# A change to a kernel

A Trainium2 kernel in raw Bass. Each change is traced through the code before it is run; then its result is given, and at the end why.

## The inputs

From the reference program:

~~~python
D_MODEL = 1024
BATCH = 1
SEQ = 256
DEPTH = 2
N_MIXERS = 2
POOL_WINDOWS = (2, 4, 8, 16)
N_POOL_GROUPS = len(POOL_WINDOWS)
POOL_GROUP_DIM = D_MODEL // N_POOL_GROUPS
HEAD_DIM = 64
N_HEADS = D_MODEL // HEAD_DIM
DIL_CONFIGS = ((128, 1), (512, 4), (2048, 16))
N_DIL_GROUPS = len(DIL_CONFIGS)
ATTN_WIDTH = N_HEADS * HEAD_DIM
QKV_WIDTH = N_DIL_GROUPS * 3 * ATTN_WIDTH
D_FF = 2816
MACARON_WEIGHT = 0.5
ALPHA = (2.0 * DEPTH) ** 0.25
BETA = (8.0 * DEPTH) ** -0.25
LN_EPS = 1e-5
MASK_VALUE = -1e30
CTX_LEN = 256
GRID_W = 64
EPS = 1e-6
N_MOD = 9
FNET_GROUPS = 4
FNET_GROUP_DIM = 128
FNET_DIM = FNET_GROUPS * FNET_GROUP_DIM
NA_HEADS = 8
NA_HEAD_DIM = 64
NA_DIM = NA_HEADS * NA_HEAD_DIM
NA_KH = 8
NA_KW = 16
AB_IN_DIM = FNET_DIM + 3 * NA_DIM
AB_OUT_DIM = FNET_DIM + NA_DIM
MLA_HEADS = 8
MLA_NOPE = 128
MLA_ROPE = 64
MLA_V = 128
MLA_Q_RANK = 384
MLA_KV_RANK = 128
MLA_IN_DIM = MLA_Q_RANK + MLA_KV_RANK + MLA_ROPE
ROPE_BASE = 10000.0
Q_BLOCK = 128
def setup_inputs(seed=0):
    out = dict(first_inputs(seed))
    for name, value in second_inputs(seed + 1).items():
        if name != "x":
            out[name + "_2"] = value
    return out
def setup_inputs(seed=0):
    import zlib
    import numpy as np
    out = dict(_drawn_inputs(seed))
    spreads = {}
    factors = {'norm_g_2': 8.0,
     'ab_rpb_2': 8.0,
     'mla_g_q_2': 8.0,
     'mla_g_kv_2': 24.094,
     'final_g_2': 7.884}
    for name, (base, spread) in spreads.items():
        noise = np.random.default_rng([zlib.crc32(name.encode()), seed]).standard_normal(out[name].shape)
        drawn = base * np.exp(spread * noise) if base else spread * noise
        out[name] = jnp.asarray(drawn.astype(out[name].dtype))
    for name, factor in factors.items():
        out[name] = (out[name] * factor).astype(out[name].dtype)
    return out
~~~

## The kernel

This version passes the check below. Parts that the changes do not touch are left out, as marked.

~~~python
from contextlib import ExitStack
import numpy as np
import concourse.bass as bass
from concourse import mybir
F32 = mybir.dt.float32
F32R = mybir.dt.float32r
ALU = mybir.AluOpType
ACT = mybir.ActivationFunctionType
AX_X = mybir.AxisListType.X
P = 128
S = 256
D = 1024
DC = D // P
F = 2816
FC = F // P
DEPTH = 2
ALPHA = (2.0 * DEPTH) ** 0.25
LN_EPS = 1e-5
# ... lines 19 to 29 left out
GRID_W = 64
GRID_H = S // GRID_W
RPB_H, RPB_W = 15, 31
UNIT = 2048
RAW_SLOTS = 4
# ... lines 35 to 40 stand in the diff
        return self
    activation = tensor_tensor = tensor_scalar = scalar_tensor_tensor = tensor_copy = op
# ... lines 43 to 47 left out
    def wait_ge(self, sem, n):
        if sem is not None and self.seen.get(sem.name, 0) < n:
            self.seen[sem.name] = n
            self.e.wait_ge(sem, n)
# ... lines 52 to 58 left out
    def mark(self, name, *events, by=1):
        self.count[name] = self.count.get(name, 0) + by
        for event in events:
            self.value[event] = (name, self.count[name])
        return self.sem.get(name), by
    def at(self, *event):
        if not self.wet:
            return None, 0
        name, n = self.value[event]
        return self.sem[name], n
class Attention:
    def __init__(self, k, tag, items, begin, keys, bufs, groups, alone=(7,)):
        self.tag, self.items, self.begin, self.keys, self.groups = tag, items, begin, keys, groups
# ... lines 72 to 76 left out
        at = (2 * i + j) % 8
        return self.k.m["soft"][:, what, at:at + 1]
    def diagonal(self, i, j):
        at = (2 * i + j) % 4
# ... lines 81 to 108 left out
    def gain(self, name, i):
        c = self.col[name] + i
        return self.m["cols"][:, c:c + 1]
    def ps(self, *key):
        return self.m["banks"][self.use[key]]
    def tok(self):
        return self.m["tmp"][:, :].rearrange("p (s t d) -> p s t d", s=2, t=2)
    def tmp_chunks(self):
        return self.m["tmp"][:, :].rearrange("p (d t) -> p d t", d=DC)
# ... lines 118 to 150 left out
        tmp, work, lat, const = self.m["tmp"], self.m["work"], self.m["latent"], self.m["const"]
        hi, lo = (lat[:, i * 768:(i + 1) * 768].rearrange("p (c t) -> p c t", c=3) for i in range(2))
# ... lines 153 to 166 left out
class Pe:
    def __init__(self, k, e):
        self.k, self.m, self.q, self.mark, self.at = k, k.m, Line(e), k.marks.mark, k.marks.at
# ... lines 170 to 174 left out
        self.norming = None
    def bank(self, *key, alone=None):
        b = alone
        if b is None:
            b = self.ring.pop(0)
            self.ring.append(b)
        if not self.k.marks.wet:
            self.k.use[key] = b
        if b in self.user:
            self.q.wait_ge(*self.at("free", self.user[b]))
        self.user[b] = key
        return self.m["banks"][b]
    def take(self, src, parts=None):
# ... lines 188 to 198 left out
    def mm(self, out, lhs, rhs, start=True, stop=True, *events):
        done = self.q.e.matmul(out, lhs, rhs, start=start, stop=stop)
        if events:
            done.then_inc(*self.mark("product", *events))
# ... lines 203 to 206 left out
    def transpose(self, out, in_, *events):
        n = in_.shape[0]
        done = self.q.e.transpose(out, in_, self.m["ident"][0:n, 0:n])
        if events:
            done.then_inc(*self.mark("product", *events))
    def accumulate(self, hi, lo, out, n_k, x, events, order=None, midway=None):
        for i, c in enumerate(order or range(n_k)):
            if i == n_k // 2 and midway:
                midway()
            x_c = x(c)
            for j, o in enumerate(out):
                w = min(P, hi.shape[2] - j * P)
                self.mm3(o[0:w], (hi[:, c, j * P:j * P + w], lo[:, c, j * P:j * P + w]), x_c,
                         i == 0, i == n_k - 1, *(events[j] if i == n_k - 1 else ()))
    def inputs(self, epoch, t0, n):
        hi, lo = self.m["in_hi"], self.m["in_lo"]
        def chunk(c):
            for s in range(t0 // S, (t0 + n) // S):
# ... lines 225 to 231 stand in the diff
            unit, hi, lo = self.take(view[:, :, c0:c0 + width])
            keys = [(*tag, c0 // P + i) for i in range((width + P - 1) // P)]
# ... lines 234 to 246 stand in the diff
                        midway=self.advance)
        events = [[("full", keys[0])], [("full", keys[1]), ("used", unit)]]
        self.accumulate(hi, lo, [b[:, S:2 * S] for b in banks], DC, self.inputs(epoch, S, S), events)
    def advance(self):
# ... lines 251 to 254 left out
        self.norming = (name, step + 1) if step < 2 else None
    def mean(self, name, s, total):
        ps = self.bank("mean", name, s)
        self.q.wait_ge(*self.at("ones"))
        self.q.wait_ge(*self.at("total", name, s))
        self.mm(ps[:, 0:S], self.m["mean_w"][:, :], total, True, True, ("full", ("mean", name, s)))
# ... lines 261 to 264 left out
        layer, n, half = self.halves.pop(0)
# ... lines 266 to 291 left out
        ps = self.bank("cols")
# ... lines 293 to 295 left out
    def ffn(self, i, epoch, out_norm, both_norm=None):
# ... lines 297 to 302 left out
        for g, (first, last) in enumerate(self.k.groups(n)):
# ... lines 304 to 324 left out
            streams = n == 2 * S and last == FC
            for d0 in range(0, DC - 2 if streams else DC, 2):
                keys = [("down", i, g, d0), ("down", i, g, d0 + 1)]
                banks = [self.bank(*key) for key in keys]
                for f0, f1 in parts:
                    unit, hi, lo = self.take(down[:, f0:f1, d0 * P:d0 * P + 2 * P])
                    if i == 3 and d0 == 0 and f1 == last:
                        self.mean("ctx", 1, self.m["tmp"][:, S:2 * S])
                    for d in range(2):
                        events = ([("full", keys[d])] if f1 == last else []) + ([("used", unit)] if d else [])
                        for f in range(f0, f1):
                            self.q.wait_ge(*self.at("h", i, f))
                            self.mm3(banks[d][:, 0:n],
# ... lines 338 to 351 stand in the diff
        units = [self.take(down[:, f0:f1, (DC - 2) * P:]) for f0, f1 in parts]
        for s in BOTH:
            keys = [("down", i, g, DC - 2, s), ("down", i, g, DC - 1, s)]
            banks = [self.bank(*key) for key in keys]
            for (f0, f1), (unit, hi, lo) in zip(parts, units):
# ... lines 357 to 364 left out
                if s == 1 and f0 == first:
                    self.norming = (both_norm, 0)
                    self.advance()
        self.advance()
    def first_products(self, gate, up):
# ... lines 370 to 378 stand in the diff
        self.mean("lat", 0, self.m["tmp"][:, 0:S])
# ... lines 380 to 392 stand in the diff
        self.project(("pool_in",), a["pool_w_in"][0], D, self.inputs(epoch, 0, S), S, backwards=True)
        unit, hi, lo = self.take(a["pool_w_group"][0].rearrange("g (c p) e -> p (g c) e", p=P))
        for e in reversed(range(DC)):
# ... lines 396 to 398 left out
            for c in (2 * g, 2 * g + 1):
                events = [("full", ("pool_y", e))] + ([("used", unit)] if e == 0 else [])
                self.mm3(ps[:, 0:S], (hi[:, c, j:j + P], lo[:, c, j:j + P]), (h_hi[:, c, :], h_lo[:, c, :]),
                         c % 2 == 0, c % 2 == 1, *(events if c % 2 else ()))
# ... lines 403 to 410 stand in the diff
            if step < len(items):
                scores(items[step], self.bank("scores", tag, step), ("full", ("scores", tag, step)))
# ... lines 413 to 452 left out
        rows = self.m["tmp"][:, 0:2048].rearrange("p (t n) -> p t n", t=n_tiles)
# ... lines 454 to 458 left out
                               *([("full", ("rows", tag, c))] if t == n_tiles - 1 else ()))
    def value_rows(self, tag, w_dram, x, n_tiles):
        n_k, n = w_dram.shape[0] // P, w_dram.shape[1]
        view = w_dram.rearrange("(k p) n -> p k n", p=P)
        width = min(UNIT // n_k, 512, n)
        for c0 in range(0, n, width):
# ... lines 465 to 472 left out
                    events = [("full", ("v", *tag, c0, t))] + ([("used", unit)] if t == n_tiles - 1 else [])
                    self.mm(ps[:, 0:width], xl[:, tok], hi[:, c, :], False, c == n_k - 1,
                            *(events if c == n_k - 1 else ()))
    def dilated_mixer(self, epoch):
# ... lines 477 to 501 left out
        for hq in range(HEADS // 4):
            for g in range(DIL_GROUPS):
                for which in range(3):
                    c0 = (g * 3 + which) * D + hq * quad
                    if which < 2:
                        self.project(("qk", hq, g, which), w_qkv[:, c0:c0 + quad], quad, x, S)
                    else:
                        self.value_rows(("dil", hq, g), w_qkv[:, c0:c0 + quad], x, 2)
                    self.attend_slot(att, slot, scores, values)
                    slot += 1
# ... lines 512 to 519 stand in the diff
        x = self.inputs(epoch, 0, n)
        uT, qT, kT, v = self.k.na_buffers()
# ... lines 522 to 547 left out
        for place, (name, i, c0) in enumerate(self.k.na_units()):
# ... lines 549 to 607 left out
        unit, hi, lo = self.take(view[:, :, D - 2 * P:])
# ... lines 609 to 619 left out
        ps = self.bank("sum", name)
# ... lines 621 to 624 left out
    def mla_mixer(self, epoch):
# ... lines 626 to 637 left out
        ps = self.bank("kr")
        self.mm(ps[:, 0:n], b["dup"], b["kr"][0:ROPE, :], True, True, ("full", ("kr",)))
        ps = self.bank("kr_turned")
# ... lines 641 to 659 left out
        unit, hi, lo = self.take(a["mla_w_uk_2"][0].rearrange("(k p) n -> p k n", p=P))
# ... lines 661 to 677 left out
            h = item[1]
            return [b["v"][:, c, h * P:(h + 1) * P] for c in range(4)]
# ... lines 680 to 686 stand in the diff
            ps = self.bank("out", d)
            x = self.m["x"][:, d, 0:S]
            self.transpose(ps[:, 0:P], x[:, 0:P])
            self.transpose(ps[:, P:2 * P], x[:, P:2 * P], ("full", ("out", d)))
# ... lines 691 to 705 stand in the diff
        self.fourier_na_mixer("rA")
        self.ffn(5, "rB", None, "rC")
# ... lines 708 to 711 left out
class Act:
    def __init__(self, k, e):
        self.k, self.m, self.q, self.mark, self.at = k, k.m, Line(e), k.marks.mark, k.marks.at
        self.taken = self.split = self.place = 0
        self.norming = None
        self.tmp_free, self.stat_free, self.h_free, self.in_free = [], [], [], []
        self.chunk_free = {}
        self.x = {}
    def free(self, events):
        for event in events:
            self.q.wait_ge(*self.at(*event))
    def take(self, ahead=SPLIT_SLOTS):
# ... lines 724 to 737 left out
        name, layer, i, shift, step = self.norming
# ... lines 739 to 748 left out
        self.norming = (name, layer, i, shift, step + 1) if step < 2 else None
    def root(self, name, s, t0, n=S, silu_next=False):
        v, y = (self.m["stat"][:, i, t0:t0 + n] for i in range(2))
        self.q.wait_ge(*self.at("variance", name, s))
        self.q.e.activation(y, v, ACT.Ln).then_inc(*self.mark("log", ("log", name, s)))
        self.q.wait_ge(*self.at("log", name, s))
        self.q.e.activation(y, y, ACT.Exp, scale=-0.5).then_inc(*self.mark("root", ("rough_root", name, s)))
        if silu_next:
            self.q.e.preload_act_table_set("silu_and_others")
    def rms_chunks(self, name, layer, shift, s, chunks):
        tmp, tok = self.k.tmp_chunks(), slice(s * S, s * S + S)
        for d in chunks:
# ... lines 761 to 763 left out
            self.q.e.activation(self.m["in_hi"][:, d, tok], tmp[:, d, tok], ACT.Identity, bias=sh).then_inc(
                *self.mark("in_hi", ("in_hi", name, d, s)))
    def feed_norm(self, name, d, streams):
# ... lines 767 to 771 left out
        self.q.e.activation(self.k.tmp_chunks()[:, d, t0:t0 + n], self.m["x"][:, d, t0:t0 + n],
                            ACT.Square).then_inc(
            *self.mark("squared", *(("x_square", name, d, s) for s in streams)))
    def residual(self, events, norm, d, streams):
        for s, event in zip(streams, events):
# ... lines 777 to 782 stand in the diff
        for d in range(DC):
            self.x[s, d] = ("x", name, d)
            if s == 0:
                self.q.wait_ge(*self.at("x", name, d))
                self.q.e.activation(self.m["in_hi"][:, d, 0:S], self.m["x"][:, d, 0:S], ACT.Copy).then_inc(
                    *self.mark("in_hi", ("in_hi", name, d, 0)))
        self.tmp_free = self.tmp_free + [("full", ("ctx" if s else "x", DC - 1))]
    def columns(self):
        ps, cols = self.k.ps("cols"), self.m["cols"]
# ... lines 792 to 795 left out
        c0 = self.k.col["c_2"]
# ... lines 797 to 799 left out
        self.stat_free = [("full", ("cols",))]
    def ffn(self, i, out_norm, streams=(0,), both=None):
# ... lines 802 to 804 left out
        for g, (first, last) in enumerate(self.k.groups(n)):
            for f0 in range(first, last, 2):
# ... lines 807 to 819 left out
                for f in (f0, f0 + 1):
# ... lines 821 to 827 left out
                    self.q.e.activation(h_hi[:, f - first, :], h32, ACT.Copy).then_inc(
# ... lines 829 to 836 left out
            by_stream = n == 2 * S and last == FC
            for d0 in range(0, DC - 2 if by_stream else DC, 2):
                for f0, f1 in parts:
# ... lines 840 to 848 stand in the diff
                self.take(SPLIT_SLOTS - 1)
# ... lines 850 to 857 left out
        self.chunk_free = {}
# ... lines 859 to 867 left out
    def first_products(self):
        self.take(2)
        self.layer_norm("ln5", 5, split=False, meanwhile=lambda: self.take(1), feed="lat")
        self.root("lat", 0, 0, silu_next=True)
        self.rms_chunks("r40", 0, 0, 0, range(DC))
# ... lines 873 to 907 stand in the diff
            self.chunk_free = {}
    def project(self, n_out, evacuate, backwards=False):
        width = min(2 * P, n_out)
        for c0 in sorted(range(0, n_out, width), reverse=backwards):
            self.take(SPLIT_SLOTS)
            for j in range((width + P - 1) // P):
                evacuate(c0 // P + j)
    def pool_mixer(self):
# ... lines 916 to 918 left out
        def keep(d):
            self.q.wait_ge(*self.at("full", ("pool_in", d)))
            self.free(self.tmp_free)
            self.q.e.activation(padded[:, d, pad:pad + S], self.k.ps("pool_in", d)[:, 0:S], ACT.Copy).then_inc(
                *self.mark("pool_u", ("free", ("pool_in", d))))
            if d % 2:
                g = d // 2
                stat = self.m["stat"][:, g % 2, :].rearrange("p (d t) -> p d t", d=2)
                self.q.wait_ge(*self.at("mixed32", g))
                self.free(self.h_free)
                self.q.e.activation(h_hi[:, 2 * g:2 * g + 2, :], stat, ACT.Copy).then_inc(
                    *self.mark("mixed_hi", ("mixed_hi", g)))
        self.project(D, keep, backwards=True)
        self.in_free = [("full", ("pool_in", 1))]
        self.take()
        for e in reversed(range(DC)):
# ... lines 935 to 938 left out
            self.q.e.activation(t, self.k.ps("pool_y", e)[:, 0:S], ACT.Copy,
                                scale=self.k.gain("pool_scale", e)).then_inc(
                *self.mark("pool_y", ("free", ("pool_y", e))))
            self.q.wait_ge(*self.at("free", ("pool_y", e)))
# ... lines 943 to 949 stand in the diff
        buf, exps = self.k.attention_buffers()
        for step in range(len(items) + 3):
            if step < len(items):
                n = keys(items[step])
                p = exps[step % 3][:, 0:n]
                src = p if biased(items[step]) else self.k.ps("scores", tag, step)[:, 0:n]
                neg, total = (m["soft"][:, i, step % 4:step % 4 + 1] for i in (1, 2))
# ... lines 957 to 959 left out
                self.q.e.activation(p, src, ACT.Exp, bias=neg, scale=scale, accum_out=total).then_inc(
# ... lines 961 to 996 left out
            self.q.e.activation(self.m["in_hi"][:, chunk0 + c, 0:n], self.k.ps("rows", tag, c)[:, 0:n],
                                ACT.Copy).then_inc(*self.mark("in_hi", ("in_hi", name, chunk0 + c, 0)))
        self.tmp_free = [("full", ("rows", tag, n_chunks - 1))]
    def value_rows(self, tag, k_rows, n, n_tiles, dst):
        width = min(UNIT // (k_rows // P), 512, n)
        for c0 in range(0, n, width):
# ... lines 1003 to 1009 left out
    def dilated_mixer(self):
# ... lines 1011 to 1015 left out
            self.q.e.activation(self.m["in_hi"][:, chunk, tok], self.k.ps("attended", "dil", chunk)[:, 0:S],
                                ACT.Copy).then_inc(*self.mark("in_hi", ("in_hi", "dil_rows", chunk, 1)))
        slot = -9
        for hq in range(HEADS // 4):
            qT, kT, v = self.k.dilated_buffers(hq)
            for g in range(DIL_GROUPS):
                self.h_free = entry_free if hq < 2 else [("full", ("scores", "dil", 4 * hq - 5, 1))]
                for which, dst, factor in ((0, qT, HEAD ** -0.5), (1, kT, 1.0)):
                    def keep(c, key=("qk", hq, g, which), dst=dst, factor=factor, g=g):
                        self.q.wait_ge(*self.at("full", (*key, c)))
                        self.free(self.h_free)
                        self.q.e.activation(dst[:, g, c, :], self.k.ps(*key, c)[:, 0:S], ACT.Copy,
                                            scale=factor).then_inc(*self.mark("kept", ("free", (*key, c))))
# ... lines 1029 to 1037 left out
        self.tmp_free = self.h_free = [("values", "dil", 15)]
        def add(d):
# ... lines 1040 to 1043 left out
            self.free([self.x[0, d - 2]] if d > 1 else [])
            self.free(self.stat_free)
# ... lines 1046 to 1051 stand in the diff
    def fourier_na_mixer(self):
        n = 2 * S
# ... lines 1054 to 1056 left out
        def attended(c):
            self.free(self.in_free)
            self.q.e.activation(self.m["in_hi"][:, 4 + c, 0:n], self.k.ps("attended", "na", c)[:, 0:n],
                                ACT.Copy).then_inc(*self.mark("in_hi", ("in_hi", "na_rows", 4 + c, 0)))
# ... lines 1061 to 1091 left out
            self.q.e.activation(self.m["in_hi"][:, g, 0:n], self.k.ps("four", g)[:, 0:n], ACT.Copy).then_inc(
                *self.mark("in_hi", ("in_hi", "na_rows", g, 0)))
# ... lines 1094 to 1097 left out
        self.tmp_free = [("full", ("four", 3))]
# ... lines 1099 to 1117 left out
        squares = self.m["work"][:, 7680:12288]
        def keep(key, dst, ps, sem, event):
            self.q.wait_ge(*self.at("full", key))
            self.q.e.activation(dst, ps, ACT.Copy).then_inc(*self.mark(sem, ("free", key), event))
# ... lines 1122 to 1144 left out
        key = ("mla_kr", 0)
# ... lines 1146 to 1171 left out
        self.tmp_free = [("full", ("v", "mla", 512, 3)), ("latent_lo", "kv", 0)]
# ... lines 1173 to 1180 left out
        self.root(name, 0, 0, silu_next=True)
        self.rms_chunks(name, layer, shift, 0, range(DC))
        self.stat_free = self.tmp_free = [("in", name, DC - 1, 0)]
# ... lines 1184 to 1214 left out
class Dve:
    def __init__(self, k, e):
        self.k, self.m, self.q, self.mark, self.at = k, k.m, Line(e), k.marks.mark, k.marks.at
# ... lines 1218 to 1221 left out
        self.norming = None
        self.tmp_free, self.stat_free, self.h_free, self.in_free = [], [], [], []
        self.x = {}
    def free(self, events):
        for event in events:
            self.q.wait_ge(*self.at(*event))
    def take(self, ahead=SPLIT_SLOTS):
# ... lines 1229 to 1267 left out
        layer, n, half = self.halves.pop(0)
# ... lines 1269 to 1278 left out
        name, layer, i, shift, scale, step = self.norming
# ... lines 1280 to 1293 left out
        self.norming = (name, layer, i, shift, scale, step + 1) if step < 2 else None
# ... lines 1295 to 1299 left out
        self.q.e.scalar_tensor_tensor(self.m["gain"][:, :, :], self.m["mod"][:, layer, scale * DC:scale * DC + DC, :],
                                      1.0, norm_g, ALU.add, ALU.mult).then_inc(*self.mark("gain", ("gain", name)))
    def variance(self, name, s, key, factor, eps, t0, n=S):
        v = self.m["stat"][:, 0, t0:t0 + n]
        self.q.wait_ge(*self.at("full", key))
        self.free(self.stat_free)
        self.q.e.tensor_scalar(v, self.k.ps(*key)[:, 0:n], factor, eps, ALU.mult, ALU.add).then_inc(
            *self.mark("variance", ("variance", name, s), ("free", key)))
    def newton(self, name, s, t0, n=S):
# ... lines 1309 to 1315 left out
        self.q.e.scalar_tensor_tensor(y, t, 1.5, y, ALU.add, ALU.mult).then_inc(
            *self.mark("newton", ("root", name, s)))
    def rms_chunks(self, name, norm, layer, shift, s, chunks):
        tmp, tok = self.k.tmp_chunks(), slice(s * S, s * S + S)
        y = self.m["stat"][:, 1, tok]
        chunks = list(chunks)
        for i, d in enumerate(chunks):
            g = self.m["gain"][:, d, s:s + 1]
            self.q.wait_ge(*self.at("root", norm, s))
            self.q.wait_ge(*self.at("gain", norm))
            self.q.wait_ge(*self.at("full", ("mean", norm, s)))
            self.q.e.scalar_tensor_tensor(tmp[:, d, tok], self.m["x"][:, d, tok], g, y, ALU.mult, ALU.mult).then_inc(
# ... lines 1328 to 1331 left out
    def rms_low(self, name, layer, shift, s, d):
        o, hi, lo = (v[:, d, s * S:s * S + S] for v in (self.k.tmp_chunks(), self.m["in_hi"], self.m["in_lo"]))
        sh = self.m["mod"][:, layer, shift * DC + d, s:s + 1]
        self.q.wait_ge(*self.at("in_hi", name, d, s))
        self.free(self.in_free)
        self.q.e.scalar_tensor_tensor(lo, o, sh, hi.bitcast(F32), ALU.add, ALU.subtract).then_inc(
            *self.mark("in_lo", ("in", name, d, s)))
    def feed_norm(self, name, d, streams):
# ... lines 1340 to 1353 stand in the diff
        if d == 0:
            return
        total = tmp[:, 0, t0:t0 + n]
        for s in streams:
            self.q.wait_ge(*self.at("x_square", name, d, s))
            self.q.wait_ge(*self.at("sum", name, d - 1, s) if d > 1 else self.at("x_square", name, 0, s))
        events = [("sum", name, d, s) for s in streams]
        if d == DC - 1:
            events += [("total", name, s) for s in streams]
# ... lines 1363 to 1373 stand in the diff
        self.q.wait_ge(*self.at("mod", layer, 2 * slot + 1))
        for s in streams:
# ... lines 1376 to 1380 left out
            self.q.e.scalar_tensor_tensor(x, p, gate, x, ALU.mult, ALU.add).then_inc(*self.mark("x_added", *events))
# ... lines 1382 to 1384 left out
    def setup(self):
        m = self.m
        self.q.e.memset(m["ones"][:, :], 1.0).then_inc(*self.mark("filled"))
        self.q.e.memset(m["mean_w"][:, :], 1.0 / D).then_inc(*self.mark("filled", ("ones",)))
# ... lines 1389 to 1400 left out
        self.tmp_free = self.tmp_free + [("full", (key, DC - 1))]
    def first_low(self, d):
        x, hi, lo = (self.m[n][:, d, 0:S] for n in ("x", "in_hi", "in_lo"))
        self.q.wait_ge(*self.at("in_hi", "x0", d, 0))
        self.q.e.tensor_tensor(lo, x, hi.bitcast(F32), ALU.subtract).then_inc(*self.mark("in_lo", ("in", "x0", d, 0)))
    def ffn(self, i, out_norm, streams=(0,), gated=None, both=None):
# ... lines 1407 to 1409 left out
        for g, (first, last) in enumerate(self.k.groups(n)):
# ... lines 1411 to 1481 left out
    def first_products(self):
# ... lines 1483 to 1485 left out
        self.variance("lat", 0, ("mean", "lat", 0), 1.0, RMS_EPS, 0)
        self.newton("lat", 0, 0)
        self.rms_chunks("r40", "lat", 0, 0, 0, range(DC))
# ... lines 1489 to 1540 stand in the diff
            self.take()
            for j in range((width + P - 1) // P):
                if evacuate:
                    evacuate(c0 // P + j)
# ... lines 1545 to 1584 left out
        self.project(D, window, backwards=True)
        self.in_free = [("full", ("pool_in", 1))]
        self.tmp_free = [("mixed32", 0)]
# ... lines 1588 to 1590 left out
            self.q.e.tensor_tensor(h_lo[:, DC + e, :], self.m["stat"][:, 2 + e % 2, 0:S],
                                   h_hi[:, DC + e, :].bitcast(F32), ALU.subtract).then_inc(
                *self.mark("pool_lo", ("pool_lo", e)))
        self.stat_free = [("pool_lo", 0)]
# ... lines 1595 to 1941 left out
def build_program(nc, a, out):
    with ExitStack() as ctx:
        place = [nc.sbuf_base + (-nc.sbuf_base) % 64]
        def at(name, shape, dtype, offset):
            return nc.alloc_sbuf_tensor_at(name, shape, dtype, offset=offset)
# ... lines 1947 to 1986 left out
        k.marks.begin(lambda name: ctx.enter_context(nc.semaphore(name)))
# ... lines 1988 to 2046 left out
def build(nc, shapes):
# ... lines 2048 to 2050 left out
    a["scratch"] = nc.dram_tensor("rpb_rows", (NA_HEADS * RPB_H, GRID_W, P), F32, kind="Internal").ap()
# ... lines 2052 to 2068 left out
~~~

## The check

Each version is built for the chip and then run in the instruction-level simulator with its race detector on. The run must end, and the outputs must be finite and agree with the reference within bounds. A version can fail by a data race, a semaphore race, a deadlock, NaN or inf, wrong values, a read of memory that it has not written, or a refusal by the build. The simulator fills memory that was never written with NaN and refuses most reads of bytes that still belong to an earlier tile.

## Change 1, to the kernel above

~~~diff
--- before.py
+++ after.py
@@ -35,6 +35,7 @@
 SPLIT_SLOTS = 3
 H_CHUNKS = 24
 FAR = 1e32
+PILOT = DC // 2
 BOTH = (0, 1)
 class Dry:
     def op(self, *args, **kwargs):
@@ -225,7 +226,7 @@
                 self.q.wait_ge(*self.at("in", epoch, c, s))
             return hi[:, c, t0:t0 + n], lo[:, c, t0:t0 + n]
         return chunk
-    def project(self, tag, w_dram, n_out, x, n, backwards=False, order=None, epoch=None):
+    def project(self, tag, w_dram, n_out, x, n, backwards=False, order=None, epoch=None, pilot=None):
         view = w_dram.rearrange("(k p) n -> p k n", p=P)
         width = min(2 * P, n_out)
         for c0 in sorted(range(0, n_out, width), reverse=backwards):
@@ -234,13 +235,14 @@
             if self.norming and n == 2 * S:
                 self.start_product(unit, hi, lo, epoch, keys)
             else:
-                self.product(unit, hi, lo, hi.shape[1], x, n, keys, order)
-    def product(self, unit, hi, lo, n_k, x, n, keys, order=None):
+                self.product(unit, hi, lo, hi.shape[1], x, n, keys, order,
+                             (lambda: self.pilot(pilot)) if pilot and c0 == PILOT * P else None)
+    def product(self, unit, hi, lo, n_k, x, n, keys, order=None, midway=None):
         banks = [self.bank(*key) for key in keys]
         events = [[("full", key)] for key in keys]
         events[-1].append(("used", unit))
         self.accumulate(hi, lo, [b[:, 0:n] for b in banks], n_k, x, events, order,
-                        self.advance if self.norming else None)
+                        self.advance if self.norming else midway)
     def start_product(self, unit, hi, lo, epoch, keys):
         banks = [self.bank(*key) for key in keys]
         self.accumulate(hi, lo, [b[:, 0:S] for b in banks], DC, self.inputs(epoch, 0, S), [(), ()],
@@ -338,14 +340,15 @@
                                      (hi[:, f - f0, d * P:d * P + P], lo[:, f - f0, d * P:d * P + P]),
                                      (h_hi[:, f - first, :], h_lo[:, f - first, :]),
                                      f == first, f == last - 1, *(events if f == f1 - 1 else ()))
-                    if f1 == last and d0 == DC - 2 and out_norm:
-                        self.mean(out_norm, 0, self.mean_total(out_norm))
+                    if out_norm and out_norm[0:2] == "ln":
+                        if f0 == first and d0 == PILOT:
+                            self.pilot(out_norm)
+                    elif f1 == last and d0 == DC - 2 and out_norm:
+                        self.mean(out_norm, 0, self.m["tmp"][:, 0:S])
                     if d0 < DC - 2:
                         self.tick()
             if streams:
                 self.down_by_stream(i, g, first, last, down, both_norm)
-    def mean_total(self, name):
-        return self.k.tmp_chunks()[:, 0, S:2 * S] if name[0:2] == "ln" else self.m["tmp"][:, 0:S]
     def down_by_stream(self, i, g, first, last, down, both_norm):
         h_hi, h_lo = self.k.h_views(2 * S)
         parts = [(first, last - 7), (last - 7, last)]
@@ -370,9 +373,9 @@
         context, latents = self.inputs("r40", S, S), self.inputs("r40", 0, S)
         units = [self.take(gate[:, :, 0:2 * P])]
         banks = [[self.bank("gate", 4, 0), self.bank("gate", 4, 1)]]
-        self.accumulate(*units[0][1:], [b[:, S:2 * S] for b in banks[0]], DC, context, [(), ()])
+        self.accumulate(*units[0][1:], [b[:, S:2 * S] for b in banks[0]], DC, context, [(), ()],
+                        midway=lambda: self.moments("ln5"))
         self.point("mixer", 4)
-        self.variance("ln5")
         units.append(self.take(up[:, :, 0:2 * P]))
         banks.append([self.bank("up", 4, 0), self.bank("up", 4, 1)])
         self.accumulate(*units[1][1:], [b[:, S:2 * S] for b in banks[1]], DC, context, [(), ()])
@@ -380,13 +383,28 @@
         for name, (unit, hi, lo), taken in zip(("gate", "up"), units, banks):
             events = [[("full", (name, 4, 0))], [("full", (name, 4, 1)), ("used", unit)]]
             self.accumulate(hi, lo, [b[:, 0:S] for b in taken], DC, latents, events)
-    def variance(self, name):
-        square = self.k.tmp_chunks()[:, :, S:2 * S]
-        ps = self.bank("var", name)
-        for d in range(DC):
-            self.q.wait_ge(*self.at("square", name, d // 2))
-            self.mm(ps[:, 0:S], self.m["mean_w"][:, :], square[:, d, :], d == 0, d == DC - 1,
-                    *([("full", ("var", name))] if d == DC - 1 else ()))
+    def pilot(self, name):
+        ps = self.bank("pilot", name)
+        self.q.wait_ge(*self.at("ones"))
+        self.q.wait_ge(*self.at("total", name, 0))
+        self.mm(ps[:, 0:S], self.m["mean_w"][:, :], self.k.tmp_chunks()[:, 0, S:2 * S], True, True,
+                ("full", ("pilot", name)))
+    def moments(self, name):
+        first, second = self.bank("first", name), self.bank("second", name)
+        chunks, w = self.k.tmp_chunks(), self.m["mean_w"][:, :]
+        self.q.wait_ge(*self.at("c_pair", name))
+        self.mm(first[:, 0:S], w, self.m["stat"][:, 2, 0:S], True, False)
+        self.q.wait_ge(*self.at("square_part", name))
+        self.mm(second[:, 0:S], w, chunks[:, 0, S:2 * S], True, False)
+        self.mm(second[:, 0:S], w, chunks[:, 1, S:2 * S], False, False)
+        for d in (DC - 2, DC - 1):
+            self.q.wait_ge(*self.at("c", name, d))
+            self.mm(first[:, 0:S], w, chunks[:, d, 0:S], False, d == DC - 1,
+                    *([("full", ("first", name))] if d == DC - 1 else ()))
+        for d in (DC - 2, DC - 1):
+            self.q.wait_ge(*self.at("square", name, d))
+            self.mm(second[:, 0:S], w, chunks[:, d, S:2 * S], False, d == DC - 1,
+                    *([("full", ("second", name))] if d == DC - 1 else ()))
     def pool_mixer(self, epoch):
         a = self.k.a
         h_hi, h_lo = self.k.h_views(S)
@@ -403,8 +421,7 @@
         def y(c):
             self.q.wait_ge(*self.at("pool_lo", c))
             return h_hi[:, DC + c, :], h_lo[:, DC + c, :]
-        self.project(("pool_out",), a["pool_w_out"][0], D, y, S, order=range(DC)[::-1])
-        self.mean("ln1", 0, self.mean_total("ln1"))
+        self.project(("pool_out",), a["pool_w_out"][0], D, y, S, order=range(DC)[::-1], pilot="ln1")
     def attend(self, tag, items, scores, parts, width, values):
         buf, exps = self.k.attention_buffers()
         for step in range(len(items) + 3):
@@ -512,8 +529,8 @@
         for slot in range(slot, att.slots):
             self.attend_slot(att, slot, scores, values)
         self.ring.append(7)
-        self.project(("dil_out",), self.k.a["attn_w_out"][0], D, self.inputs("dil_rows", S, S), S)
-        self.mean("ln4", 0, self.mean_total("ln4"))
+        self.project(("dil_out",), self.k.a["attn_w_out"][0], D, self.inputs("dil_rows", S, S), S,
+                     pilot="ln4")
     def fourier_na_mixer(self, epoch):
         m, w_in = self.m, self.k.a["ab_w_in_2"][0]
         n = 2 * S
@@ -680,7 +697,7 @@
         self.attend("mla", self.k.mla_items(), scores, lambda item: 4, P, values)
         self.turn_rows("mla", 2, DC, ("mla", 15))
         self.project(("mla_out",), a["mla_w_o_2"][0], D, self.inputs("mla_rows", 0, S), S)
-        self.mean("rE", 0, self.mean_total("rE"))
+        self.mean("rE", 0, self.m["tmp"][:, 0:S])
     def finish(self):
         for d in range(DC):
             self.q.wait_ge(*self.at("scaled", d))
@@ -691,15 +708,15 @@
     def program(self):
         self.setup()
         self.ffn(0, "x0", "ln0")
-        self.variance("ln0")
+        self.moments("ln0")
         self.pool_mixer("ln0")
-        self.variance("ln1")
+        self.moments("ln1")
         self.ffn(1, "ln1", "ln2")
-        self.variance("ln2")
+        self.moments("ln2")
         self.ffn(2, "ln2", "ln3")
-        self.variance("ln3")
+        self.moments("ln3")
         self.dilated_mixer("ln3")
-        self.variance("ln4")
+        self.moments("ln4")
         self.ffn(3, "ln4", "ln5")
         self.period = 2
         self.ffn(4, "r40", None, "rA")
@@ -777,6 +794,18 @@
             self.x[s, d] = event
         if norm:
             self.feed_norm(norm, d, streams)
+    def feed_layer_norm(self, name, d):
+        chunks = self.k.tmp_chunks()
+        self.free(self.tmp_free)
+        if d == PILOT:
+            for r in range(0, PILOT, 2):
+                self.q.wait_ge(*self.at("c", name, r + 1))
+                self.q.e.activation(chunks[:, r:r + 2, S:2 * S], chunks[:, r:r + 2, 0:S], ACT.Square).then_inc(
+                    *self.mark("squared", ("square", name, r + 1)))
+        if d >= PILOT:
+            self.q.wait_ge(*self.at("c", name, d))
+            self.q.e.activation(chunks[:, d, S:2 * S], chunks[:, d, 0:S], ACT.Square).then_inc(
+                *self.mark("squared", ("square", name, d)))
     def setup(self):
         self.transpose_in("x0", 0)
     def transpose_in(self, name, s):
@@ -840,9 +869,12 @@
                     self.take()
                     if i == 3 and d0 == 0:
                         self.context_norm(parts.index((f0, f1)))
+                layer = out_norm[0:2] == "ln"
                 for d in (d0, d0 + 1):
                     self.residual([("x", i, g, d, s) for s in streams],
-                                  out_norm if last == FC and out_norm[0:2] != "ln" else None, d, streams)
+                                  out_norm if last == FC and not layer else None, d, streams)
+                    if layer:
+                        self.feed_layer_norm(out_norm, d)
             self.h_free = [("full", ("down", i, g, DC - 1))]
             if by_stream:
                 self.take()
@@ -873,35 +905,39 @@
         self.stat_free = self.tmp_free = [("in", "r40", DC - 1, 0)]
         self.split_to(self.taken + 2)
     def layer_norm(self, name, index, permuted=False, split=True, meanwhile=None, feed=None):
-        tmp = self.k.tmp_chunks()
-        centred, square = tmp[:, :, 0:S], tmp[:, :, S:2 * S]
-        for r0 in range(0, DC, 2):
-            self.q.wait_ge(*self.at("centred", name, r0 // 2))
-            self.q.e.activation(square[:, r0:r0 + 2, :], centred[:, r0:r0 + 2, :], ACT.Square).then_inc(
-                *self.mark("squared", ("square", name, r0 // 2)))
+        chunks = self.k.tmp_chunks()
+        key = ("first", name)
+        self.q.wait_ge(*self.at("full", key))
+        self.q.e.activation(self.m["stat"][:, 2, 0:S], self.k.ps(*key)[:, 0:S], ACT.Square).then_inc(
+            *self.mark("squared", ("mean_square", name)))
         if meanwhile:
             meanwhile()
         self.root(name, 0, 0, silu_next=split and index % 3 != 0)
+        def keep(d):
+            self.q.wait_ge(*self.at("normed", name, d))
+            self.q.e.activation(self.m["x"][:, d, 0:S], chunks[:, d, 0:S], ACT.Identity,
+                                bias=self.k.gain("ln_bias", index * DC + d)).then_inc(
+                *self.mark("x_act", ("x", name, d)))
         for d in range(DC):
-            gain, bias = self.k.gain("ln_gain", index * DC + d), self.k.gain("ln_bias", index * DC + d)
-            c, hi = centred[:, d, :], self.m["in_hi"][:, d, 0:S]
-            c_ = c
-            if permuted:
-                c_, hi = c.rearrange("p (c b a) -> p c b a", a=4, b=4), hi.rearrange("p (a b c) -> p c b a", a=4, b=4)
-            self.q.wait_ge(*self.at("normed", name, d))
+            self.x[0, d] = ("x", name, d)
             if split:
+                hi, q = self.m["in_hi"][:, d, 0:S], chunks[:, d, 0:S]
+                if permuted:
+                    q, hi = q.rearrange("p (c b a) -> p c b a", a=4, b=4), hi.rearrange("p (a b c) -> p c b a", a=4, b=4)
+                self.q.wait_ge(*self.at("normed", name, d))
                 self.free(self.in_free)
-                self.q.e.activation(hi, c_, ACT.Identity, scale=gain, bias=bias).then_inc(
+                self.q.e.activation(hi, q, ACT.Identity, bias=self.k.gain("ln_bias", index * DC + d)).then_inc(
                     *self.mark("in_hi", ("in_hi", name, d, 0)))
-            if d % 2:
-                self.q.e.activation(self.m["x"][:, d, 0:S], c, ACT.Identity, scale=gain, bias=bias).then_inc(
-                    *self.mark("x_act", ("x", name, d)))
-            self.x[0, d] = ("x", name, d)
-            self.chunk_free[d] = [("x", name, d)] + ([("in_hi", name, d, 0)] if split else [])
+            elif d % 2:
+                keep(d)
+            self.chunk_free[d] = [("x", name, d)]
             if feed and d > 1:
                 self.feed_norm(feed, d - 2, (0,))
+        if split:
+            for d in range(DC):
+                keep(d)
         self.stat_free = [("normed", name, DC - 1)]
-        self.tmp_free = self.chunk_free[DC - 1] + self.stat_free
+        self.tmp_free = [("x", name, DC - 1)] + ([("in", name, DC - 1, 0)] if split else self.stat_free)
         if feed:
             self.feed_norm(feed, DC - 2, (0,))
             self.feed_norm(feed, DC - 1, (0,))
@@ -943,7 +979,7 @@
             self.q.e.activation(h_hi[:, DC + e, :], t, ACT.Copy).then_inc(*self.mark("pool_hi", ("pool_hi", e)))
         self.stat_free = [("pool_lo", 0)]
         self.tmp_free = [("mixed32", 0)]
-        self.project(D, lambda d: self.residual([("x", "pool", d)], None, d, (0,)))
+        self.project(D, lambda d: self.feed_layer_norm("ln1", d))
         self.h_free = [("full", ("pool_out", DC - 1))]
     def attend(self, tag, items, keys, biased, scale):
         m = self.m
@@ -1046,6 +1082,7 @@
             self.q.e.activation(t.rearrange("p (c b a) -> p c b a", a=4, b=4), natural, ACT.Copy).then_inc(
                 *self.mark("kept", ("free", key)))
             self.residual([("x", "dil", d)], None, d, (0,))
+            self.feed_layer_norm("ln4", d)
         self.project(D, add)
         self.in_free = [("full", ("dil_out", DC - 1))]
         self.stat_free = [("x", "dil", DC - 1)]
@@ -1340,14 +1377,14 @@
         t0, n = streams[0] * S, S * len(streams)
         tmp = self.k.tmp_chunks()
         if name[0:2] == "ln":
-            if d == 0:
+            if d == 0 or d >= PILOT:
                 return
             total = tmp[:, 0, S:2 * S]
             self.q.wait_ge(*self.at(*self.x[0, d]))
             self.free(self.tmp_free)
             self.q.wait_ge(*self.at("sum", name, d - 1, 0) if d > 1 else self.at(*self.x[0, 0]))
             first = self.m["x"][:, 0, 0:S] if d == 1 else total
-            events = [("sum", name, d, 0)] + ([("total", name, 0)] if d == DC - 1 else [])
+            events = [("sum", name, d, 0)] + ([("total", name, 0)] if d == PILOT - 1 else [])
             self.q.e.tensor_tensor(total, first, self.m["x"][:, d, 0:S], ALU.add).then_inc(
                 *self.mark("summed", *events))
             return
@@ -1363,11 +1400,52 @@
         self.q.e.tensor_tensor(total, total, tmp[:, d, t0:t0 + n], ALU.add).then_inc(*self.mark("summed", *events))
     def add_scaled(self, event, key, d, src, norm):
         x = self.m["x"][:, d, 0:S]
+        if d == PILOT:
+            self.pilot(norm)
+        if d >= PILOT:
+            c = self.k.tmp_chunks()[:, d, 0:S]
+            self.q.wait_ge(*self.at("ahead", norm, d))
+            self.q.e.tensor_tensor(c, c, src, ALU.add).then_inc(
+                *self.mark("x_added", event, ("c", norm, d), *([("free", key)] if key else ())))
+            self.x[0, d] = event
+            if d == PILOT + 1:
+                self.moment_parts(norm)
+            return
         self.q.wait_ge(*self.at(*self.x[0, d]))
         self.q.e.scalar_tensor_tensor(x, x, ALPHA, src, ALU.mult, ALU.add).then_inc(
             *self.mark("x_added", event, *([("free", key)] if key else ())))
         self.x[0, d] = event
         self.feed_norm(norm, d, (0,))
+    def pilot(self, name):
+        x, chunks, key = self.m["x"][:, :, 0:S], self.k.tmp_chunks(), ("pilot", name)
+        minus = self.m["stat"][:, 3, 0:S]
+        self.q.wait_ge(*self.at("full", key))
+        self.free(self.stat_free)
+        self.q.e.tensor_scalar(minus, self.k.ps(*key)[:, 0:S], -float(DC // PILOT), None, ALU.mult).then_inc(
+            *self.mark("pilot", ("minus", name), ("free", key)))
+        self.q.wait_ge(*self.at("minus", name))
+        self.free(self.tmp_free)
+        for d in range(PILOT, DC):
+            self.q.wait_ge(*self.at(*self.x[0, d]))
+            self.q.e.scalar_tensor_tensor(chunks[:, d, 0:S], x[:, d, :], ALPHA, minus, ALU.mult, ALU.add).then_inc(
+                *self.mark("pilot", ("ahead", name, d)))
+        both = minus[:, None, :].broadcast_to([P, 2, S])
+        for r in range(0, PILOT, 2):
+            self.q.e.tensor_tensor(chunks[:, r:r + 2, 0:S], x[:, r:r + 2, :], both, ALU.add).then_inc(
+                *self.mark("pilot", ("c", name, r), ("c", name, r + 1)))
+    def moment_parts(self, name):
+        chunks = self.k.tmp_chunks()
+        self.q.wait_ge(*self.at("c", name, PILOT + 1))
+        self.q.e.tensor_tensor(self.m["stat"][:, 2, 0:S], chunks[:, PILOT, 0:S], chunks[:, PILOT + 1, 0:S],
+                               ALU.add).then_inc(*self.mark("moment_part", ("c_pair", name)))
+        total = chunks[:, 0:2, S:2 * S]
+        self.q.wait_ge(*self.at("square", name, PILOT - 1))
+        self.q.e.tensor_tensor(total, total, chunks[:, 2:4, S:2 * S], ALU.add).then_inc(
+            *self.mark("moment_part", ("squares", name)))
+        self.q.wait_ge(*self.at("squares", name))
+        self.q.wait_ge(*self.at("square", name, PILOT + 1))
+        self.q.e.tensor_tensor(total, total, chunks[:, 4:6, S:2 * S], ALU.add).then_inc(
+            *self.mark("moment_part", ("square_part", name)))
     def add_gated(self, layer, slot, event, key, d, streams, norm):
         ps = self.k.ps(*key)
         self.q.wait_ge(*self.at("full", key))
@@ -1489,52 +1567,63 @@
         self.stat_free = self.tmp_free = []
         self.split_to(self.taken + 2)
     def layer_norm(self, name, index, permuted=False, split=True, meanwhile=None, feed=None):
-        x = self.m["x"][:, :, 0:S]
-        centred = self.k.tmp_chunks()[:, :, 0:S]
-        key = ("mean", name, 0)
-        mean = self.k.ps(*key)[:, 0:S][:, None, :].broadcast_to([P, 2, S])
-        self.q.wait_ge(*self.at("full", key))
-        self.free(self.tmp_free)
-        for r0 in range(0, DC, 2):
-            events = [("centred", name, r0 // 2)] + ([("free", key)] if r0 == DC - 2 else [])
-            self.q.e.tensor_tensor(centred[:, r0:r0 + 2, :], x[:, r0:r0 + 2, :], mean, ALU.subtract).then_inc(
-                *self.mark("centred", *events))
+        chunks, x = self.k.tmp_chunks(), self.m["x"][:, :, 0:S]
+        first, second = ("first", name), ("second", name)
+        mean = self.k.ps(*first)[:, 0:S][:, None, :].broadcast_to([P, 2, S])
+        def centre(r):
+            c = chunks[:, r:r + 2, 0:S]
+            events = [("centred", name, r)] + ([("free", first)] if r == DC - 2 else [])
+            self.q.wait_ge(*self.at("full", first))
+            self.q.wait_ge(*self.at("c", name, r + 1))
+            self.q.wait_ge(*self.at("square", name, r + 1))
+            self.q.e.tensor_tensor(c, c, mean, ALU.subtract).then_inc(*self.mark("centred", *events))
+        centre(0)
+        v = self.m["stat"][:, 0, 0:S]
+        self.q.wait_ge(*self.at("full", second))
+        self.q.wait_ge(*self.at("mean_square", name))
+        self.q.e.scalar_tensor_tensor(v, self.k.ps(*second)[:, 0:S], LN_EPS, self.m["stat"][:, 2, 0:S], ALU.add,
+                                      ALU.subtract).then_inc(*self.mark("variance", ("variance", name, 0),
+                                                                        ("free", second)))
+        centre(2)
+        centre(4)
         if meanwhile:
             meanwhile()
-        self.variance(name, 0, ("var", name), 1.0, LN_EPS, 0)
         self.newton(name, 0, 0)
         y = self.m["stat"][:, 1, 0:S]
+        self.q.wait_ge(*self.at("root", name, 0))
         for d in range(DC):
             gain, bias = self.k.gain("ln_gain", index * DC + d), self.k.gain("ln_bias", index * DC + d)
-            c = centred[:, d, :]
-            self.q.wait_ge(*self.at("root", name, 0))
-            self.q.e.tensor_tensor(c, c, y, ALU.mult).then_inc(*self.mark("normed", ("normed", name, d)))
-            if d % 2 == 0:
-                self.q.wait_ge(*self.at("normed", name, d))
-                self.q.e.tensor_scalar(x[:, d, :], c, gain, bias, ALU.mult, ALU.add).then_inc(
-                    *self.mark("x_dve", ("x", name, d)))
+            c = chunks[:, d, 0:S]
+            if d == 2:
+                centre(6)
+            self.q.wait_ge(*self.at("centred", name, d - d % 2))
+            self.q.e.scalar_tensor_tensor(c, c, gain, y, ALU.mult, ALU.mult).then_inc(
+                *self.mark("normed", ("normed", name, d)))
             self.x[0, d] = ("x", name, d)
             if split and d:
-                self.layer_low(name, d - 1, permuted)
+                self.layer_low(name, d - 1, index, permuted)
+            elif not split and d % 2 == 0:
+                self.q.wait_ge(*self.at("normed", name, d))
+                self.q.e.tensor_scalar(x[:, d, :], c, bias, None, ALU.add).then_inc(
+                    *self.mark("x_dve", ("x", name, d)))
             if feed and d > 1:
                 self.feed_norm(feed, d - 2, (0,))
         self.stat_free = []
         self.tmp_free = [("x", name, DC - 1)]
         if split:
-            self.layer_low(name, DC - 1, permuted)
-            self.tmp_free.append(("in_hi", name, DC - 1, 0))
+            self.layer_low(name, DC - 1, index, permuted)
         if feed:
             self.feed_norm(feed, DC - 2, (0,))
             self.feed_norm(feed, DC - 1, (0,))
-    def layer_low(self, name, d, permuted):
-        o, hi, lo = (self.m[n][:, d, 0:S] for n in ("x", "in_hi", "in_lo"))
+    def layer_low(self, name, d, index, permuted):
+        q, hi, lo = self.k.tmp_chunks()[:, d, 0:S], *(self.m[n][:, d, 0:S] for n in ("in_hi", "in_lo"))
         if permuted:
-            o = o.rearrange("p (c b a) -> p c b a", a=4, b=4)
+            q = q.rearrange("p (c b a) -> p c b a", a=4, b=4)
             hi, lo = (v.rearrange("p (a b c) -> p c b a", a=4, b=4) for v in (hi, lo))
-        self.q.wait_ge(*self.at("x", name, d))
         self.q.wait_ge(*self.at("in_hi", name, d, 0))
         self.free(self.in_free)
-        self.q.e.tensor_tensor(lo, o, hi.bitcast(F32), ALU.subtract).then_inc(*self.mark("in_lo", ("in", name, d, 0)))
+        self.q.e.scalar_tensor_tensor(lo, q, self.k.gain("ln_bias", index * DC + d), hi.bitcast(F32), ALU.add,
+                                      ALU.subtract).then_inc(*self.mark("in_lo", ("in", name, d, 0)))
     def project(self, n_out, evacuate, backwards=False):
         width = min(2 * P, n_out)
         for c0 in sorted(range(0, n_out, width), reverse=backwards):
~~~

### Trace

1. Hunks in order.
- `PILOT = 4`.
- Pe: `project`/`product` gain `pilot`/`midway`. `ffn` issues `pilot` at `d0 == 4` for "ln" norms. `mean_total` goes. `first_products` calls `moments` midway.
- Pe: `variance` is replaced by `pilot` (one bank) and `moments` (banks "first" and "second"). Pool and dilated projections pass `pilot=`.
- Act: `feed_layer_norm` squares chunks early into tmp columns 256:512. `layer_norm` squares the "first" bank into `stat[:, 2]`, writes x after the splits, and alters `chunk_free` and `tmp_free`.
- Dve: `add_scaled` for d >= 4 writes tmp instead of x. `pilot` and `moment_parts` use stat 3 and 2. `layer_norm` centres again from the "first" bank. `layer_low` reads tmp.

2. Is the arithmetic right? Chunks 0..3 are summed and multiplied by `mean_w` = 1/1024, then by `-float(DC // PILOT)` = -2, giving minus the mean of those 512 values. So c0..c3 sum to zero over partitions, and "first" needs only c4+c5 (`c_pair`), c6 and c7. "second" takes chunk 0 (squares 0+2+4), chunk 1 (1+3+5), then 6 and 7. The variance is `second + LN_EPS - first^2`. Gain is applied with y, then bias is added. Values agree.

3. First trips on Dve. At d=0 `feed_norm` returns. d=1 writes total = x0+x1, d=2 adds x2, and d=3 adds x3 and marks "total". At d=4 `pilot` waits for full, writes `minus`, waits for it, and writes `ahead` 4..7 and c pairs 0 and 2. x4..x7 are waited for by `self.at(*self.x[0, d])`; x0..x3 were waited for in the add and `feed_norm`. The in-place add waits for `("ahead", norm, d)`. Writers precede readers.

4. Could the Act squares overwrite the total that Pe's pilot reads? The square of chunk 0 lands on columns 256:512 of chunk 0, the same bytes. Act first waits for `("c", name, 1)`, which Dve writes after full pilot, so the matmul has ended. The order is transitive.

5. `moment_parts` at d=5 waits for c5 (c4 is earlier on that semaphore), square 3, "squares" and square 5, so each add has its input. Act supplies square 5 in its own d=5 trip without needing anything later from Dve.

6. Is there a cycle? In `project`, Pe stops at i=4 of the unit with c0=512 for "total", which Dve marks at d=3, before evacuating chunk 4. Dve then waits for full pilot, issued before full 4. Act's d=4 trip waits for c1, c3, c4, in the dilated projection after its own stat copy. In `ffn` the pilot comes after `f0 == first`, when that unit's "used" is attached. Full d=0..3 came earlier, so the waits point backwards.

7. Are the bank frees complete? The pilot bank is freed by `minus`, "second" by the variance op, and "first" by the r=6 centring. Act's read of "first" is covered, because Dve waits for `("mean_square", name)` before the variance op and long before r=6. Reuse by Pe is safe.

8. Operands: `tensor_tensor(c, c, mean, ...)` and the variance op each have one PSUM tensor, and outputs are 4-byte SBUF data. Pe writes "first" and "second" in separate banks, each opened with start=True. They are legal.

9. `chunk_free` drops in_hi, while `layer_low` now reads tmp. Can the next ffn overwrite chunk d under that read? Some reuse sites are left out. A scratch write after a gate or up product is covered: each needs all eight `("in", name, c, 0)` events, which `layer_low` marks. Where such a product precedes the write, this closes. Act's `tmp_free` names `("in", name, 7, 0)`, and Dve's names the last x, which follows all Act reads of the chunks.

10. Non-split ln5: even x chunks come from Dve, odd ones from Act, matching `keep(d)` under `elif d % 2`. The lat square reuses chunk d after `("x", name, d)` where it frees `chunk_free`; those lines are left out. In the split case all x come from Act after `normed`, when Dve has finished its reads of old x.

11. Stat slots. `c_pair` in stat 2 is read by Pe and overwritten by Act only after full first. `minus` in stat 3 follows `stat_free`. In the dilated projection the slot of `t` stands in left-out lines, so whether it meets stat 3 cannot be decided.

12. Who touches the "first" bank after full? Act: `self.q.wait_ge(*self.at("full", key))`, then `activation(self.m["stat"][:, 2, 0:S], self.k.ps(*key)[:, 0:S], ACT.Square)`. Dve: `centre(0)` waits for full first, c1 and square 1, then reads `mean = self.k.ps(*first)...`. Square 1 was marked at Act's d=4 trip, long before. Both engines are released by the same Pe increment.

13. Does a later wait separate them? Dve's wait for `mean_square` stands after `centre(0)`, so it orders only `centre(2)` and later ones. Act has no wait on `("centred", name, 0)` before its Square. So on 128 partitions ScalarE and VectorE read one bank, columns 0:256, with nothing between. The Trainium skill's PSUM page counts this as a collision, reads against reads included: ScalarE-read with VectorE-read raised the error and gave wrong data on every execute measured. The before version's `layer_norm` had only Dve on the mean bank, with Act reading SBUF.

14. Is the overlap likely? The last "first" matmul is followed by four waits and matmuls for "second". In that window both readers have only full first outstanding if they arrived early, and they start together. It recurs for ln0 to ln5.

15. Weighing: values, event names, cycle checks and frees close; the `t` slot and some reuse sites stay undecidable. The one printed access pair without order is Act's Square against Dve's `centre(0)` on the "first" bank. Both being reads leaves some doubt whether the detector reports it. The forecast is a PSUM bank conflict at ln0.

Verdict before the run: it fails with a data race (chance of passing: 42 in 100).

### Result

The version was refused by the build.

~~~text
AssertionError: scalar_tensor_tensor: in1 lowers to [[4096, 128], [1, 16], [16, 4], [64, 4]], which has 3 free dimensions of more than one element; the compiler back end takes at most two besides the partition dimension (contiguous dimensions merge: slice or rearrange the operand so that they do, or issue one scalar_tensor_tensor per outer index) (the compiler back end: "ScalarTensorTensor instruction requires 2D or 3D inputs")
  line 2080, in <lambda>: block.vector(lambda e: Dve(k, e).program())
  line 1948, in program: self.layer_norm("ln3", 3, permuted=True)
  line 1604, in layer_norm: self.layer_low(name, d - 1, index, permuted)
  line 1625, in layer_low: self.q.e.scalar_tensor_tensor(lo, q, self.k.gain("ln_bias", index * DC + d), hi.bitcast(F32), ALU.add,
~~~

## Trying a fix

The message says that `in1` of a `scalar_tensor_tensor` has free dimensions 16, 4 and 4 at steps 1, 16 and 64, and that two is the most the compiler back end takes. `in1` is `hi.bitcast(F32)` in `layer_low`; ln3, with `permuted=True`, views `hi` as `p c b a`, and none of those steps merge. Before, the same view went into a `tensor_tensor`; change 1 set the fault off by folding the bias in there. Reversing the order only moves the three dimensions to `q`. A repair needs one instruction per index of `a`: `hi` and `lo` are then runs of 64, and `q` has two dimensions. Only the last may publish `("in", name, d, 0)`. The other new `scalar_tensor_tensor` calls whose operands are printed have plain rows.

~~~diff
--- before.py
+++ after.py
@@ -1618,11 +1618,15 @@
     def layer_low(self, name, d, index, permuted):
         q, hi, lo = self.k.tmp_chunks()[:, d, 0:S], *(self.m[n][:, d, 0:S] for n in ("in_hi", "in_lo"))
+        parts = [(q, hi, lo)]
         if permuted:
-            q = q.rearrange("p (c b a) -> p c b a", a=4, b=4)
-            hi, lo = (v.rearrange("p (a b c) -> p c b a", a=4, b=4) for v in (hi, lo))
+            q = q.rearrange("p (c b a) -> p a b c", a=4, b=4)
+            hi, lo = (v.rearrange("p (a b c) -> p a b c", a=4, b=4) for v in (hi, lo))
+            parts = [(q[:, r, :, :], hi[:, r, :, :], lo[:, r, :, :]) for r in range(4)]
         self.q.wait_ge(*self.at("in_hi", name, d, 0))
         self.free(self.in_free)
-        self.q.e.scalar_tensor_tensor(lo, q, self.k.gain("ln_bias", index * DC + d), hi.bitcast(F32), ALU.add,
-                                      ALU.subtract).then_inc(*self.mark("in_lo", ("in", name, d, 0)))
+        for i, (q, hi, lo) in enumerate(parts):
+            events = [("in", name, d, 0)] if i == len(parts) - 1 else []
+            self.q.e.scalar_tensor_tensor(lo, q, self.k.gain("ln_bias", index * DC + d), hi.bitcast(F32), ALU.add,
+                                          ALU.subtract).then_inc(*self.mark("in_lo", *events))
     def project(self, n_out, evacuate, backwards=False):
         width = min(2 * P, n_out)
~~~

Each ln3 operand now has at most two free dimensions, and the same `a`, `b`, `c` indices still pair. The four increments of `in_lo` are counted by `mark`, so the published value covers all four writes; ln3 adds 24 counts. The build refusal hid whatever the simulator would have found: the two reads of the "first" bank in step 13, and the `stat` slot of step 11. Those keep the odds only moderately above even. Chance of passing: 60 in 100.

The patched version failed with a data race.

~~~text
PsumBankConflict: PSUM bank conflict (core 0): DVE READ(bank1) and the earlier Activation READ(bank1) both use PSUM bank 1, partitions 0-31, and nothing orders them: the earlier instruction is Activation instruction #100 and engine DVE is only synchronized with Activation instructions through #97. Two engines may not access one 2048-byte PSUM bank within the same 32-partition quadrant at the same time, reads included and whether or not their bytes overlap (here partitions 0-127 on Activation and 0-127 on DVE): the bank is one single-ported RAM per partition and the hardware does not arbitrate. On trn2 the NEFF runs to completion and NRT reports TRAINIUM_NC_ERROR_TYPE_PSUM_COLLISION (NRT_EXEC_COMPLETED_WITH_ERR, code 1004), a colliding read can return corrupted data and a colliding Activation or DVE write is mostly dropped; measured for every pairing of a PE write, an Activation read or write and a DVE read or write in one block, clean across quadrants and across banks. Order the two with a semaphore wait, or put them on different banks. (neuron-cc's scheduler fences such pairs, in a 
~~~

### A second try, on top of the first

The first fault is gone: the build now succeeds, and the simulator shows the second fault it hid, the one of step 13. DVE's read of bank 1 is most likely `centre(0)`, taking `mean` from the "first" bank in ln0; Activation instruction #100 is likely the Square of that bank. Squares 6 and 7 would be #98 and #99, between the #97 that DVE is synchronized through and #100. Both readers are released by full "first", and DVE waits for `mean_square` only after `centre(0)`. The message is cut within its note on neuron-cc. A repair needs every `centre` behind the Square, so the wait belongs inside `centre`. The Square needs nothing from a `centre`, so no cycle forms. "pilot" and "second" are printed with DVE as their only reader.

~~~diff
--- before.py
+++ after.py
@@ -1575,4 +1575,5 @@
             events = [("centred", name, r)] + ([("free", first)] if r == DC - 2 else [])
             self.q.wait_ge(*self.at("full", first))
+            self.q.wait_ge(*self.at("mean_square", name))
             self.q.wait_ge(*self.at("c", name, r + 1))
             self.q.wait_ge(*self.at("square", name, r + 1))
~~~

DVE now reads the "first" bank only once Activation's Square of it has completed, in all six norms from ln0 to ln5. The wait before the variance op becomes redundant and harmless. Activation reaches the Square after its own squares, whose inputs DVE has already written, so a deadlock is unlikely. What remains is whatever ln0 hid in later stages: the `stat` slot in the dilated projection, and reuse of tmp chunks under `layer_low`, both resting on left-out lines. Chance of passing: 68 in 100.

The patched version passed the check.

The run confirms that both faults are gone for the check; it was not a run on a chip. The patch cures them and keeps the change. It gives up the overlap of `centre(0)` with Act's Square, and ln3 issues four instructions per chunk in `layer_low`. Later centrings already followed `mean_square`. Matching #98 to #100 with squares rests partly on left-out lines. The wait before the variance op can now go. Neither repair was the only one, as the two tries put it: slicing by `b` would also leave each ln3 operand at most two free dimensions, and a wait of the Square on `("centred", name, 0)` would also have ordered the two reads.

## Why change 1 failed

The limit on the operands of `scalar_tensor_tensor` comes from the build's message. The earlier `layer_low` was protected because its `tensor_tensor` read x, which already held the bias, and that operation passed the build with the same permuted views.

The second fault falls under the PSUM rule of step 13, which the simulator applies to two reads as well. Before the change, `layer_norm` on Act read only SBUF up to the root, so Dve was the only reader of the mean bank.

On a chip. The build refuses this version, so no program exists and nothing reaches a chip.

The trace in hindsight. Step 8 went wrong by what it left out: "They are legal" holds for the operations that it names, and rested on one PSUM tensor per operation, 4-byte outputs and separate banks. It never looked at the new `scalar_tensor_tensor` in `layer_low`. Step 1 recorded only that `layer_low` reads tmp, not that its operation had changed from `tensor_tensor`, and no step expanded the permuted view.

Steps 12 and 13 named a real fault, which the build's refusal hid and the first try's run reported; the doubt in step 15 about reads is settled by that run. The verdict's data race was thus present, but it was not the first failure. Step 13 overstates one point: the PSUM page reports the error on every execute measured, but wrong data for colliding readers only mostly.

The places that steps 9 and 11 left open, tmp reuse and the slot of `t`, raised nothing in the run that passed.

To carry over. When a change brings in a `scalar_tensor_tensor` or alters the views that one takes, write out every operand's access pattern, permuted callers included, and merge only contiguous neighbours. More than two remaining free dimensions of more than one element are refused by this build. A refusal by the build does not clear the hazards found by reading: order two engines' reads of one PSUM bank too, where they share a 32-partition quadrant.
